# A change to a kernel

A Trainium2 kernel in raw Bass. Each change is traced through the code before it is run; then its result is given, and at the end why.

## The inputs

From the reference program:

~~~python
D_MODEL = 1024
BATCH = 1
SEQ = 1024
DEPTH = 1
DEC_BATCH = 1
DEC_SEQ = 32
PAST_LEN = 2048
CHUNK = 64
N_META = 16
Q_BLOCK = 128
EPS = 1e-6
NEG = -1e30
MLA_HEADS = 8
QK_NOPE = 64
QK_ROPE = 32
V_DIM = 64
Q_LORA = 256
KV_LORA = 128
ROPE_BASE = 10000.0
ATTN_SCALE = (QK_NOPE + QK_ROPE) ** -0.5
MLA_DIM = MLA_HEADS * V_DIM
MLA_COLS = Q_LORA + KV_LORA + QK_ROPE
RWKV_HEADS = 8
RWKV_HEAD = 64
RWKV_DIM = RWKV_HEADS * RWKV_HEAD
DECAY_LORA = 64
AAA_LORA = 64
GATE_LORA = 128
LNX_EPS = 64e-5
RWKV_COLS = 3 * RWKV_DIM + DECAY_LORA + AAA_LORA + GATE_LORA
IN_COLS = MLA_COLS + RWKV_COLS
MIX_DIM = MLA_DIM + RWKV_DIM
D_FF = -(-8 * D_MODEL // (3 * 256)) * 256
kernel_name = 'hymba_mla_rwkv7_streaming_step'
~~~

## The kernel

This version passes the check below. Parts that the changes do not touch are left out, as marked.

~~~python
import numpy as np
from contextlib import ExitStack
import concourse.bass as bass
from concourse import mybir
F32 = mybir.dt.float32
ALU = mybir.AluOpType
ACT = mybir.ActivationFunctionType
AX = mybir.AxisListType
P = 128
D = 1024
KD = D // P
SEQ, META, SAMPLE, PAST = 1024, 16, 32, 2048
CHUNK = 64
TILES = SEQ // P + 1
SAMPLE_ROW = CHUNK
H = 8
NOPE, ROPE, VD = 64, 32, 64
QKD = NOPE + ROPE
# ... lines 19 to 27 left out
KEYS = META + SEQ
# ... lines 29 to 36 left out
ATTN_SCALE = float(QKD) ** -0.5
NEG = -1e30
# ... lines 39 to 48 left out
CON = {}
# ... lines 50 to 56 left out
def constants():
# ... lines 58 to 62 left out
    same = row[:, None] // CHUNK == row[None, :] // CHUNK
# ... lines 64 to 81 left out
    inv = np.float32(10000.0) ** (-np.arange(half, dtype=np.float32) / np.float32(half))
    pos = np.zeros((TILES, P), np.float32)
# ... lines 84 to 90 left out
def bcast(ap, axis, n):
    shape = list(ap.shape)
    shape.insert(axis, n)
    return ap.unsqueeze(axis).broadcast_to(shape)
def is_first(t):
    return type(t) is int and t == 0
def wait(e, sem, value):
    if type(value) is int and value <= 0:
        return
    e.wait_ge(sem, value)
class Chain:
    def __init__(self, engine, sem, per_tile):
        self.e, self.sem, self.per_tile, self.t, self.n = engine, sem, per_tile, 0, 0
    def tile(self, t):
        if self.n and self.n != self.per_tile:
            raise ValueError(f"{self.sem} counts {self.n} a tile, not {self.per_tile}")
        self.t, self.n = t, 0
    def __call__(self, ins):
        self.n += 1
        ins.then_inc(self.sem, 1)
        self.e.wait_ge(self.sem, self.t * self.per_tile + self.n)
def layer_inputs(nc, g, io, phase):
    sb, sem = phase.sb, g.sem
    pb = g.pb
# ... lines 115 to 179 left out
    def c_(name, rows=slice(0, P)):
        a, w = CON[name]
        return con[rows, a:a + w]
    ident = c_("ident")
    heads = lambda ap: ap.rearrange("p (h n) -> p h n", h=H)
    half = ROPE // 2
    names = """x_in0 x_in1 s_loaded x_scaled x_squared ssq_ps rstd_ok ip_ps p_ok sh_in lat_ssq lat_ok kr_ok latT_ps latT_ok
# ... lines 187 to 190 left out
        st_lat st_kv st_rw st_end init_ok mask_ok pe_waited sp_waited mean_ok st3_ms st3_ok st24_ms st24_ok n8_ms n8_ok v8_ms v8_ok dve_chain act_chain pool_chain dve_once act_once pool_once""".split()
    s = {n: sem(n) for n in names}
    w_piece = [sem(f"w_piece{n}") for n in range(IPC)]
# ... lines 194 to 206 left out
    def _(sp):
# ... lines 208 to 213 left out
        for dst, src in ((vec[:, :], io.vec.partition_broadcast(P)), (wq[:, :, :], io.w_q_up), (wkv[:, :], io.w_kv_up),
                         (w2a2[:, :], io.w2a2), (g2[:, :], io.g2), (SS_[:, :, :], io.state_wkv)):
            sp.dma_start(dst, src).then_inc(s["s_loaded"], 16)
        def apart():
            sp.nop().then_inc(s["sp_waited"], 1)
        def store_rw(t):
            wait(sp, s["rwT_ok"], t + 1)
            apart()
            sp.dma_start(io.rwT[:, :, bass.ds(t * P, P)], rwT[:, :, :]).then_inc(s["st_rw"], 16)
        def step(t, b, u):
# ... lines 224 to 226 left out
            if is_first(t):
                sp.wait_ge(s["init_ok"], 1)
                sp.dma_start(proj[b][P - 1:P, MLA:], proj[b][META - 1:META, MLA:]).then_inc(s["sh_in"], 16)
                sp.dma_start(sh[1:CHUNK, :], pr[0:CHUNK - 1, :]).then_inc(s["sh_in"], 16)
                sp.dma_start(sh[CHUNK + 1:, :], pr[CHUNK:P - 1, :]).then_inc(s["sh_in"], 16)
                sp.dma_start(sh[CHUNK:CHUNK + 1, :], io.state_shift).then_inc(s["sh_in"], 16)
# ... lines 233 to 246 left out
            if is_first(t):
                sp.dma_start(io.c_p[0:META, :], lat[0:META, QL:]).then_inc(s["st_lat"], 16)
                sp.dma_start(io.kr_p[0:META, :], kr[0:META, :]).then_inc(s["st_lat"], 16)
                sp.dma_start(io.c_s, lat[SAMPLE_ROW:SAMPLE_ROW + SAMPLE, QL:]).then_inc(s["st_lat"], 16)
                sp.dma_start(io.kr_s, kr[SAMPLE_ROW:SAMPLE_ROW + SAMPLE, :]).then_inc(s["st_lat"], 16)
            else:
                sp.dma_start(io.c_p[bass.ds(t * P + (META - P), P), :], lat[:, QL:]).then_inc(s["st_lat"], 16)
                sp.dma_start(io.kr_p[bass.ds(t * P + (META - P), P), :], kr[:, :]).then_inc(s["st_lat"], 16)
# ... lines 255 to 259 left out
            if is_first(t):
                sp.dma_start(io.kT[:, :, 0:META], kts[:, :, 0:META]).then_inc(s["st_kv"], 16)
                sp.dma_start(io.v[0, 0:META], vst[0:META]).then_inc(s["st_kv"], 16)
                sp.dma_start(g.v_new[:, :, :], vst[SAMPLE_ROW:SAMPLE_ROW + SAMPLE]).then_inc(s["st_kv"], 16)
            else:
                sp.dma_start(io.kT[:, :, bass.ds(t * P + (META - P), P)], kts).then_inc(s["st_kv"], 16)
                sp.dma_start(io.qT[:, :, bass.ds(t * P - P, P)], qts).then_inc(s["st_kv"], 16)
                sp.dma_start(io.v[bass.ds(t, 1)].rearrange("a p h n -> (a p) h n"), vst).then_inc(s["st_kv"], 16)
        tiles(sp, step)
        last = TILES - 1
        sp.dma_start(io.shift_p, proj[last % 2][P - 1:P, MLA:]).then_inc(s["st_end"], 16)
        sp.wait_ge(s["S_ok"], 2 * TILES)
        for out, S in ((io.wkv_s, SS_), (io.wkv_p, SP_)):
# ... lines 273 to 277 left out
        sp.wait_ge(s["st_lat"], 32 * TILES + 32)
        sp.wait_ge(s["st_kv"], 48 * TILES)
        sp.wait_ge(s["st_rw"], 16 * TILES)
    @block.tensor
    def _(pe):
        def apart():
            pe.nop().then_inc(s["pe_waited"], 1)
        def mm(out, lhsT, rhs, start=True, stop=True):
            return pe.matmul(out, lhsT, rhs, start=start, stop=stop)
        def fill(t, b, u):
            n, part = u // 2, u % 2
# ... lines 289 to 311 left out
        def step(t, b, u):
# ... lines 313 to 339 left out
            pe.transpose(pb[7][:, P:2 * P], sg[:, :], ident).then_inc(s["loraT_ps"], 1)
# ... lines 341 to 447 left out
    def _(act):
        run = Chain(act, s["act_chain"], ACT_STEPS)
        def evac(t, b, n):
            if n == 0:
                wait(act, s["rstd_ok"], t + 1)
                if not is_first(t):
                    wait(act, s["sh_in"], t * 32 + 48)
            wait(act, s["ip_ps"], t * IPC + n + 1)
            act.activation(proj[b][:, n * IPW:(n + 1) * IPW], pb[n % 2][:, 0:IPW], ACT.Copy, scale=rstd[b][:, 0:1]
                           ).then_inc(s["p_ok"], 1)
        def rw_evac(t):
            wait(act, s["rwT_ps"], t + 1)
            wait(act, s["st_rw"], t * 16)
            act.activation(rwT[:, :, :], pb[5][:, :].rearrange("p (j n) -> p j n", j=4), ACT.Copy).then_inc(s["rwT_ok"], 1)
        def step(t, b, u):
# ... lines 463 to 465 left out
            def ev(n):
# ... lines 467 to 470 left out
            run(act.activation(junk[:, 0:KVL], pr[:, QL:QL + KVL], ACT.Square, accum_out=st3[:, 1:2]))
            act.activation(junk[:, 0:ROPE], pr[:, QL + KVL:MLA], ACT.Square, accum_out=st3[:, 2:3]).then_inc(s["lat_ssq"], 1)
            ev(0)
            wait(act, s["latT_ps"], t + 1)
            act.activation(latT[:, :], pb[2][:, 0:QL + KVL], ACT.Copy).then_inc(s["latT_ok"], 1)
# ... lines 476 to 479 left out
            act.activation(lw[:, LORA:P], xm[:, 3 * RW + LORA:3 * RW + P], ACT.Copy).then_inc(s["lw_ok"], 1)
            act.activation(sg[:, :], xm[:, 3 * RW + P:], ACT.Tanh, scale=0.5).then_inc(s["sg_e"], 1)
# ... lines 482 to 488 left out
            run(act.activation(vst[:, 0:4, :], kv[0][:, :, NOPE:], ACT.Copy))
            act.activation(vst[:, 4:8, :], kv[1][:, :, NOPE:], ACT.Copy).then_inc(s["v_ok"], 1)
            ev(1)
            wait(act, s["loraT_ps"], t + 1)
            act.activation(loraT[:, :], pb[7][:, 0:2 * P], ACT.Copy).then_inc(s["loraT_ok"], 1)
            wait(act, s["z_ok"], t + 1)
            act.activation(sig[:, :], sig[:, :], ACT.Tanh, scale=0.5).then_inc(s["z_e"], 1)
            wait(act, s["a_ok_z"], t + 1)
            act.activation(aB[:, :], aB[:, :], ACT.Tanh, scale=0.5).then_inc(s["a_e"], 1)
# ... lines 498 to 500 left out
            run(act.activation(kts[:, 0:4, :], pb[3][0:QKD, :].rearrange("p (h n) -> p h n", h=4), ACT.Copy))
            act.activation(kts[:, 4:8, :], pb[4][0:QKD, :].rearrange("p (h n) -> p h n", h=4), ACT.Copy).then_inc(s["kts_ok"], 1)
            wait(act, s["qT_ps"], t + 1)
            run(act.activation(qts[:, 0:4, :], pb[5][0:QKD, :].rearrange("p (h n) -> p h n", h=4), ACT.Copy))
            last = act.activation(qts[:, 4:8, :], pb[6][0:QKD, :].rearrange("p (h n) -> p h n", h=4), ACT.Copy)
            if is_first(t):
                last.then_inc(s["act_once"], 1)
                act.wait_ge(s["act_once"], 1)
                act.activation(g.k_new[:, :, :], kts[:, :, SAMPLE_ROW:SAMPLE_ROW + SAMPLE], ACT.Copy).then_inc(s["act_once"], 1)
                last = act.activation(g.q_new[:, :, :], qts[:, :, SAMPLE_ROW:SAMPLE_ROW + SAMPLE], ACT.Copy)
            last.then_inc(s["qts_ok"], 1)
            ev(2)
            wait(act, s["cum_ps"], t + 1)
            act.activation(rR[:, :], pb[2][:, :], ACT.Exp).then_inc(s["rR_e"], 1)
            act.activation(kK[:, :], pb[2][:, :], ACT.Exp, scale=-1.0).then_inc(s["kK_e"], 1)
            act.activation(aA[:, :], pb[7][:, :], ACT.Exp).then_inc(s["aA_e"], 1)
            act.activation(pc[:, :], pb[3][:, 0:8], ACT.Exp).then_inc(s["pc_ok"], 1)
            wait(act, s["XT_ps"], t + 1)
            run(act.activation(XT[:, 0], pb[3][:, :].rearrange("p (a n) -> p a n", a=4), ACT.Copy))
            act.activation(XT[:, 1], pb[4][:, :].rearrange("p (a n) -> p a n", a=4), ACT.Copy).then_inc(s["XT_act"], 1)
            ev(3)
            wait(act, s["G_ps"], t + 1)
            wait(act, s["st_kv"], t * 48 + 48)
            run(act.activation(Lraw[:, 0::2, :], pb[5][:, 0:256].rearrange("p (h n) -> p h n", h=4), ACT.Copy))
            act.activation(Lraw[:, 1::2, :], pb[6][:, 0:256].rearrange("p (h n) -> p h n", h=4), ACT.Copy).then_inc(s["Lraw_ok"], 1)
            for i in range(n_lv):
                wait(act, s["ED_ps"], t * n_lv + i + 1)
                act.activation(Em, pb[4][:, :].rearrange("p (h n) -> p h n", h=H), ACT.Copy).then_inc(s["E_ok"], 1)
                if i == 0:
                    ev(4)
                if i == 2:
                    ev(5)
            for c in range(2):
                wait(act, s["U_ps"], t * 2 + c + 1)
                q = slice(64 * c, 64 * c + 64)
                act.activation(U[q, :], pb[2][q, :], ACT.Copy).then_inc(s["U_ok"], 1)
            wait(act, s["yc_ok"], t + 1)
            act.activation(tmp[:, :], yb[:, :], ACT.Square).then_inc(s["ysq_ok"], 1)
        for n in range(IPC):
            evac(0, 0, n)
        tiles(act, step)
        run.tile(0)
        rw_evac(TILES - 1)
    @block.gpsimd
    def _(pool):
        run = Chain(pool, s["pool_chain"], POOL_STEPS)
        tt = pool.tensor_tensor
        def rsqrt(out, ms, ok, ready, t, n):
            wait(pool, s[ready], t + 1)
            tt(out, ms, c_("minus_half")[:, 0:n], ALU.pow).then_inc(s[ok], 1)
        def scale_x(t, b, u):
# ... lines 552 to 555 left out
            tt(xt[b][:, :, :], xt[b][:, :, :], bcast(gmix[:, :], 2, P), ALU.mult).then_inc(s["x_scaled"], 1)
        def step(t, b, u):
# ... lines 558 to 575 left out
            wait(pool, s["a_ok"], t + 1)
# ... lines 577 to 584 left out
            tt(heads(kk[:, :]), heads(v), bcast(b8[:, :], 2, CHUNK), ALU.mult).then_inc(s["bonv_ok"], 1)
            wait(pool, s["Lraw_ok"], t + 1)
            n_lv = len(LEVELS)
            for i in range(n_lv):
                if i >= 2:
                    wait(pool, s["T1_ps"], t * n_lv + i - 1)
                tt(Ls[i % 2], Lraw, bcast(c_("levels")[:, i * 64:(i + 1) * 64], 1, H), ALU.mult).then_inc(s["Ls_ok"], 1)
# ... lines 592 to 603 left out
    def _(dve):
        run = Chain(dve, s["dve_chain"], DVE_STEPS)
        tt, ts, stt = dve.tensor_tensor, dve.tensor_scalar, dve.scalar_tensor_tensor
        red = lambda out, in_: dve.tensor_reduce(out, in_, AX.X, ALU.add)
        def named(ins, name, value):
            ins.then_inc(s[name], 1)
# ... lines 610 to 613 left out
        def step(t, b, u):
# ... lines 615 to 647 left out
            for i in range(2):
                run(tt(k96[:, 4 * i:4 * i + 4, 0:NOPE], kv[i][:, :, 0:NOPE], bcast(st24[:, 4 * i:4 * i + 4], 2, NOPE), ALU.mult))
            named(dve.tensor_copy(k96[:, :, NOPE:], bcast(kr[:, :], 1, H)), "k96_ok", t + 1)
# ... lines 651 to 653 left out
            for i in range(2):
                run(tt(q96[:, 4 * i:4 * i + 4, 0:NOPE], qp[i][:, :, 0:NOPE], bcast(st24[:, 8 + 4 * i:12 + 4 * i], 2, NOPE), ALU.mult))
                run(tt(q96[:, 4 * i:4 * i + 4, NOPE:], qp[i][:, :, NOPE:], bcast(st24[:, 16 + 4 * i:20 + 4 * i], 2, ROPE), ALU.mult))
            run(tt(q96[:, :, 0:NOPE], q96[:, :, 0:NOPE], bcast(g_qk[:, :], 1, H), ALU.mult))
            run(tt(q96[:, :, NOPE:], q96[:, :, NOPE:], bcast(v_("qn_rope_g"), 1, H), ALU.mult))
            rot = q96[:, :, NOPE:]
            run(tt(rope2[:, 0], rot, bcast(tb[:, 0:ROPE], 1, H), ALU.mult))
            run(tt(rope2[:, 1], rot, bcast(tb[:, ROPE:], 1, H), ALU.mult))
# ... lines 662 to 671 left out
            named(ts(aB[:, :], aB[:, :], 0.5, 0.5, ALU.mult, ALU.add), "a_ok", t + 1)
# ... lines 673 to 676 left out
            named(tt(heads(kk[:, :]), heads(kk[:, :]), bcast(n8[:, :], 2, CHUNK), ALU.mult), "kk_ok", t + 1)
# ... lines 678 to 693 left out
            named(dve.tensor_copy(XT[:, 3], pb[6][:, :].rearrange("p (a n) -> p a n", a=4)), "XT_dve", t + 1)
            wait(dve, s["G_ps"], t + 1)
            for i, bank in enumerate((7, 2)):
                g4 = pb[bank][:, :].rearrange("p (h n) -> p h n", h=4)
                run(tt(Em[:, i::2, :], g4[:, :, 0:64], bcast(c_("b_mask")[:, 0:64], 1, 4), ALU.mult))
                run(tt(GB[:, i::2, :], g4[:, :, 64:], bcast(c_("b_mask")[:, 64:], 1, 4), ALU.mult))
            named(tt(Em, Em, bcast(c_("eye"), 1, H), ALU.add), "E_ok", t * (n_lv + 1) + 1)
            run(tt(GK[:, 0::2, :], pb[3][:, :].rearrange("p (h n) -> p h n", h=4), bcast(c_("k_mask"), 1, 4), ALU.mult))
            run(tt(GK[:, 1::2, :], pb[4][:, :].rearrange("p (h n) -> p h n", h=4), bcast(c_("k_mask"), 1, 4), ALU.mult))
            wait(dve, s["Lraw_ok"], t + 1)
            run(tt(Dm, Lraw, bcast(c_("first"), 1, H), ALU.mult))
            named(tt(Dm, Dm, bcast(c_("eye"), 1, H), ALU.add), "D_ok", t * n_lv + 1)
            wait(dve, s["pc_ok"], t + 1)
            named(tt(pcm[:, :, :, :], bcast(pc[:, :].rearrange("p (j c) -> p c j", c=2), 3, 2),
                     bcast(bcast(c_("own"), 1, 4), 1, 2), ALU.mult), "gmask_ok", t + 1)
            for i in range(n_lv):
                wait(dve, s["T1_ps"], t * n_lv + i + 1)
                named(tt(T1h, pb[3][:, :].rearrange("p (h n) -> p h n", h=H), bcast(c_("eye"), 1, H), ALU.add), "T1_ok", t * n_lv + i + 1)
                wait(dve, s["ED_ps"], t * n_lv + i + 1)
                if i < n_lv - 1:
                    named(dve.tensor_copy(Dm, pb[5][:, :].rearrange("p (h n) -> p h n", h=H)), "D_ok", t * n_lv + i + 2)
            for c in range(2):
                q = slice(64 * c, 64 * c + 64)
                S = SS_ if is_first(t) and c == 1 else SP_
                wait(dve, s["SA_ps"], t * 2 + c + 1)
                named(dve.tensor_copy(SA[q, :], pb[3][q, :]), "SA_ok", t * 2 + c + 1)
                wait(dve, s["dS_ps"], t * 2 + c + 1)
                wait(dve, s["Y_ps"], t * 2 + c + 1)
                run(tt(S[:, :, :], S[:, :, :], pb[4][:, :].rearrange("p (j n) -> p j n", j=4), ALU.add))
                s8 = S[:, :, :].rearrange("p j (a n) -> p (j a) n", a=2)
                named(tt(s8, s8, bcast(pcm[:, c].rearrange("p j a -> p (j a)"), 2, CHUNK), ALU.mult), "S_ok", t * 2 + c + 1)
            y = pb[7][:, :].rearrange("p (h n) -> p h n", h=H)
            ybh = heads(yb[:, :])
            if not is_first(t):
                wait(dve, s["rwT_ps"], t)
            run(red(y8[:, :], y))
            run(ts(y8[:, :], y8[:, :], -1.0 / CHUNK, None, ALU.mult))
            named(tt(ybh, y, bcast(y8[:, :], 2, CHUNK), ALU.add), "yc_ok", t + 1)
            wait(dve, s["ysq_ok"], t + 1)
            run(red(v8[:, :], heads(tmp[:, :])))
            ts(v8[:, :], v8[:, :], 1.0 / CHUNK, LNX_EPS, ALU.mult, ALU.add).then_inc(s["v8_ms"], 1)
            wait(dve, s["v8_ok"], t + 1)
            run(tt(ybh, ybh, bcast(v8[:, :], 2, CHUNK), ALU.mult))
            run(tt(yb[:, :], yb[:, :], v_("lnx_g"), ALU.mult))
            run(tt(yb[:, :], yb[:, :], v_("lnx_b"), ALU.add))
            wait(dve, s["bonv_ok"], t + 1)
            run(tt(yb[:, :], yb[:, :], kk[:, :], ALU.add))
            wait(dve, s["gate_ps"], t + 1)
            named(tt(yb[:, :], yb[:, :], pb[6][:, :], ALU.mult), "rw_ok", t + 1)
        dve.wait_ge(s["s_loaded"], 16 * 8)
        tt(g_qk[:, :], v_("qn_nope_g"), v_("kn_nope_g"), ALU.mult).then_inc(s["dve_once"], 1)
        dve.wait_ge(s["dve_once"], 1)
        row_rms(0, 0)
        tiles(dve, step)
        run.tile(0)
def credit(e, sem, n):
    for _ in range(n):
        e.nop().then_inc(sem, 1)
# ... lines 752 to 847 stand in the diff
                pe.wait_ge(s["mt_ok"], t - 1)
# ... lines 849 to 883 stand in the diff
    def _(pool):
        pool.wait_ge(s["ms2"], 1)
# ... lines 886 to 916 stand in the diff
        dve.wait_ge(s["rw_in"], 48)
        for t in range(QT_N + 1):
            if t < QT_N:
                dve.tensor_scalar(attn[:, t, :], attn[:, t, :], norm[:, t:t + 1], None, ALU.mult).then_inc(s["scaled"], 1)
            if t:
                dve.wait_ge(s["mt_ps"], t)
                dve.tensor_tensor(g.mixT[:, 0:4, (t - 1) * P:t * P], pb[6 + (t - 1) % 2][:, :].rearrange("p (j n) -> p j n", j=4),
                                  bcast(g_attn[:, :], 2, P), ALU.mult).then_inc(s["mt_ok"], 1)
def sample_attention(nc, g, io, phase):
    sb, sem, pb, con = phase.sb, g.sem, g.pb, g.con
    CT = PAST // P
    ALL = PAST + SAMPLE
    cT = [sb(f"cT{i}", [P, P]) for i in range(2)]
    krc = [sb(f"krc{i}", [P, ROPE]) for i in range(2)]
    sq = sb("sq", [P, H, NOPE])
    r8 = sb("r8", [P, 8])
    k96 = sb("k96c", [P, H, QKD])
    kTc = [sb(f"kTc{i}", [QKD, H, P]) for i in range(2)]
    vc = sb("vc", [P, CT, H * VD])
    sc = sb("sc", [P, 2, ALL])
    pTc = sb("pTc", [P, CT + 1, P])
    top = sb("topc", [P, 2])
    total = sb("totalc", [P, 2])
    osn = sb("osn", [P, 2, VD])
    at_s = sb("at_s", [SAMPLE, H * VD])
    junk = sb("junkc", [SAMPLE, H * VD])
    norm = sb("normc", [SAMPLE, 1])
    g_attn = sb("g_attnc", [P, 4])
    ident = con[:, CON["ident"][0]:CON["ident"][0] + P]
    minus_half = con[:, CON["minus_half"][0]:CON["minus_half"][0] + 8]
    s = {n: sem("c_" + n) for n in """in0 in1 g_in kv_ps sq_ok v_ok red_ok ms_ok r_ok k_a k_b k96_ok kT_ps kT_a kT_b sc_ps sc_ok
        waited new_ps new_ok top1 top_ok p_ok tr_ps ev0 ev1 o_ps l_ok osn_ok at_in asq_ok am_ok ar_ok as_ok at_ps at_ok""".split()}
    block = phase.block()
    def cache_tiles(e, step):
        step(0, 0, 0)
        step(1, 1, 0)
        with e.Fori(1, CT // 2 - 1) as i:
            step(i * 2, 0, i)
            step(i * 2 + 1, 1, i)
        step(CT - 2, 0, CT // 2 - 1)
        step(CT - 1, 1, CT // 2 - 1)
    @block.sync
    def _(sp):
        sp.dma_start(g_attn[:, :], io.g_attn).then_inc(s["g_in"], 16)
        def step(u, b, i):
            if not (type(u) is int and u < 2):
                wait(sp, s["kv_ps"], u - 1)
                wait(sp, s["k96_ok"], u - 1)
                sp.nop().then_inc(s["waited"], 1)
            sp.dma_start(cT[b][:, :], io.cache_c[bass.ds(u, 1)].rearrange("a c n -> (a c) n")).then_inc(s[f"in{b}"], 16)
            sp.dma_start(krc[b][:, :], io.cache_kr[bass.ds(u, 1)].rearrange("a n d -> (a n) d")).then_inc(s[f"in{b}"], 16)
        step(0, 0, 0)
        step(1, 1, 0)
        with sp.Fori(1, CT // 2) as i:
            step(i * 2, 0, i)
            step(i * 2 + 1, 1, i)
        sp.wait_ge(s["osn_ok"], 2)
        for h in range(H):
            sp.dma_start(at_s[:, h * VD:(h + 1) * VD], osn[32 * (h % 4):32 * (h % 4) + 32, h // 4, :]).then_inc(s["at_in"], 16)
    @block.tensor
    def _(pe):
        def kv(u, b, i):
            pe.wait_ge(s[f"in{b}"], i * 32 + 32)
            if not (type(u) is int and u < 2):
# ... lines 981 to 985 left out
        def step(u, b, i):
            if not (type(u) is int and u == CT - 1):
                kv(u + 1, 1 - b, i + b)
            wait(pe, s["k96_ok"], u + 1)
            if not (type(u) is int and u == 0):
                wait(pe, s["kT_a"], u)
                wait(pe, s["kT_b"], u)
            for h in range(H):
                last = pe.transpose(pb[4 + h // 4][0:QKD, h % 4 * P:(h % 4 + 1) * P], k96[:, h, :], ident)
# ... lines 995 to 1009 left out
        for f in range(2):
            pe.wait_ge(s["p_ok"], f + 1)
            for a in range(0, CT + 1, 4):
                if n >= 2:
                    pe.wait_ge(s[f"ev{n % 2}"], n // 2)
                for x in range(a, min(a + 4, CT + 1)):
                    w = P if x < CT else SAMPLE
                    last = pe.transpose(pb[4 + n % 2][0:w, (x - a) * P:(x - a + 1) * P], sc[:, f, x * P:x * P + w], ident)
                last.then_inc(s["tr_ps"], 1)
                n += 1
            for k in (n - 2, n - 1):
                pe.wait_ge(s[f"ev{k % 2}"], k // 2 + 1)
            for h in range(4 * f, 4 * f + 4):
                a = 32 * (h % 4)
                for x in range(CT):
                    pe.matmul(pb[f][a:a + 32, 0:VD], pTc[:, x, a:a + 32], vc[:, x, h * VD:(h + 1) * VD], start=x == 0, stop=False)
                last = pe.matmul(pb[f][a:a + 32, 0:VD], pTc[0:SAMPLE, CT, a:a + 32], g.v_new[:, h, :], start=False, stop=True)
            last.then_inc(s["o_ps"], 1)
        pe.wait_ge(s["as_ok"], 1)
        for j in range(4):
            last = pe.transpose(pb[6][:, j * SAMPLE:(j + 1) * SAMPLE], at_s[:, j * P:(j + 1) * P], ident[0:SAMPLE, 0:SAMPLE])
        last.then_inc(s["at_ps"], 1)
    def four(bank):
        return bank.rearrange("p (h n) -> p h n", h=4)
    @block.scalar
    def _(act):
        def step(u, b, i):
            wait(act, s["kv_ps"], u + 1)
            if not (type(u) is int and u == 0):
                wait(act, s["red_ok"], u)
            for a in range(2):
                act.activation(sq[:, 4 * a:4 * a + 4, :], four(pb[2 * b + a][:, :])[:, :, 0:NOPE], ACT.Square).then_inc(s["sq_ok"], 1)
            for a in range(2):
                act.activation(vc[:, bass.ds(u, 1), 256 * a:256 * a + 256].rearrange("p u (h n) -> p (u h) n", h=4),
                               four(pb[2 * b + a][:, :])[:, :, NOPE:], ACT.Copy).then_inc(s["v_ok"], 1)
            wait(act, s["kT_ps"], u + 1)
            act.activation(kTc[b][:, 0:4, :], pb[4][0:QKD, :].rearrange("p (h n) -> p h n", h=4), ACT.Copy).then_inc(s["kT_a"], 1)
        cache_tiles(act, step)
        for f in range(2):
            act.wait_ge(s["top_ok"], 1)
            act.activation(sc[:, f, :], sc[:, f, :], ACT.Exp, bias=top[:, f:f + 1], scale=ATTN_SCALE,
                           accum_out=total[:, f:f + 1]).then_inc(s["p_ok"], 1)
        act.wait_ge(s["at_in"], 16 * H)
        act.activation(junk[:, :], at_s[:, :], ACT.Square, accum_out=norm[:, 0:1]).then_inc(s["asq_ok"], 1)
    @block.gpsimd
    def _(pool):
        def step(u, b, i):
            wait(pool, s["ms_ok"], u + 1)
            pool.tensor_tensor(r8[:, :], r8[:, :], minus_half, ALU.pow).then_inc(s["r_ok"], 1)
# ... lines 1059 to 1062 left out
    def _(dve):
        def step(u, b, i):
            wait(dve, s["sq_ok"], u * 2 + 2)
            dve.tensor_reduce(r8[:, :], sq[:, :, :], AX.X, ALU.add).then_inc(s["red_ok"], 1)
            wait(dve, s["red_ok"], u + 1)
            dve.tensor_scalar(r8[:, :], r8[:, :], 1.0 / NOPE, EPS, ALU.mult, ALU.add).then_inc(s["ms_ok"], 1)
            wait(dve, s["kT_ps"], u)
            dve.tensor_copy(k96[:, :, NOPE:], bcast(krc[b][:, :], 1, H)).then_inc(s["k_a"], 1)
            wait(dve, s["v_ok"], u * 2 + 2)
            wait(dve, s["r_ok"], u + 1)
            dve.tensor_tensor(k96[:, 0:4, 0:NOPE], four(pb[2 * b][:, :])[:, :, 0:NOPE], bcast(r8[:, 0:4], 2, NOPE), ALU.mult
                              ).then_inc(s["k_b"], 1)
            dve.tensor_tensor(k96[:, 4:8, 0:NOPE], four(pb[2 * b + 1][:, :])[:, :, 0:NOPE], bcast(r8[:, 4:8], 2, NOPE), ALU.mult
                              ).then_inc(s["k96_ok"], 1)
            wait(dve, s["kT_ps"], u + 1)
            dve.tensor_copy(kTc[b][:, 4:8, :], pb[5][0:QKD, :].rearrange("p (h n) -> p h n", h=4)).then_inc(s["kT_b"], 1)
            wait(dve, s["sc_ps"], u + 1)
            dve.tensor_copy(sc[:, :, bass.ds(u * P, P)], pb[6][:, 0:2 * P].rearrange("p (f n) -> p f n", f=2)).then_inc(s["sc_ok"], 1)
# ... lines 1081 to 1085 left out
        dve.tensor_reduce(top[:, :], sc[:, :, :], AX.X, ALU.max).then_inc(s["top1"], 1)
        dve.wait_ge(s["top1"], 1)
        dve.tensor_scalar(top[:, :], top[:, :], -ATTN_SCALE, None, ALU.mult).then_inc(s["top_ok"], 1)
        n = 0
        for f in range(2):
            for a in range(0, CT + 1, 4):
                dve.wait_ge(s["tr_ps"], n + 1)
                if f:
                    dve.wait_ge(s["o_ps"], 1)
                m = min(4, CT - a)
                if m:
                    ins = dve.tensor_copy(pTc[:, a:a + m, :], pb[4 + n % 2][:, 0:m * P].rearrange("p (x n) -> p x n", n=P))
                else:
                    ins = dve.tensor_copy(pTc[0:SAMPLE, CT, :], pb[4 + n % 2][0:SAMPLE, 0:P])
                ins.then_inc(s[f"ev{n % 2}"], 1)
                n += 1
        dve.wait_ge(s["p_ok"], 2)
        dve.reciprocal(total[:, :], total[:, :]).then_inc(s["l_ok"], 1)
        dve.wait_ge(s["l_ok"], 1)
        for f in range(2):
            dve.wait_ge(s["o_ps"], f + 1)
            dve.tensor_scalar(osn[:, f, :], pb[f][:, 0:VD], total[:, f:f + 1], None, ALU.mult).then_inc(s["osn_ok"], 1)
# ... lines 1108 to 1113 left out
        dve.tensor_tensor(g.mixT[:, 0:4, SEQ:], pb[6][:, 0:P].rearrange("p (j n) -> p j n", j=4),
                          bcast(g_attn[:, :], 2, SAMPLE), ALU.mult).then_inc(s["at_ok"], 1)
def output_projection(nc, g, io, phase):
    sb, sem, pb, con = phase.sb, g.sem, g.pb, g.con
# ... lines 1118 to 1125 left out
    ident = con[:, CON["ident"][0]:CON["ident"][0] + P]
    minus_half = con[:, CON["minus_half"][0]:CON["minus_half"][0] + TT_]
    g_ffn = sb("g_ffn", [P, KD])
    s = {n: sem("o_" + n) for n in """x_in in0 in1 waited zero ps_done h_ok sq_ok acc_ok ssq_ps ms_ok r_ok diag_ok rb_ps rb_ok u_ok""".split()}
    block = phase.block()
    @block.sync
    def _(sp):
        def load(u, b):
            sp.dma_start(wo[b][:, :, :], io.w_out[bass.ds(u, 1)].rearrange("a p k n -> (a p) k n")).then_inc(s[f"in{b}"], 16)
        load(0, 0)
        load(1, 1)
        sp.dma_start(g.hT[:, :, :], io.x_cols.rearrange("k p n -> p k n")).then_inc(s["x_in"], 16)
        sp.dma_start(g_ffn[:, :], io.g_ffn).then_inc(s["x_in"], 16)
        with sp.Fori(1, KD // 2) as i:
            for b in range(2):
                sp.wait_ge(s["ps_done"], i * 6 - 3 * (2 - b) + 3)
                sp.nop().then_inc(s["waited"], 1)
                load(i * 2 + b, b)
        sp.wait_ge(s["x_in"], 32)
    @block.tensor
    def _(pe):
        with pe.Fori(0, KD // 2) as i:
# ... lines 1148 to 1157 left out
        for t, w in enumerate(width):
# ... lines 1159 to 1161 left out
        for t, w in enumerate(width):
# ... lines 1163 to 1165 left out
    def _(pool):
        pool.wait_ge(s["ms_ok"], 2)
        pool.tensor_tensor(row_ms[:, :], row_ms[:, :], minus_half, ALU.pow).then_inc(s["r_ok"], 1)
    @block.vector
    def _(dve):
        credit(dve, s["h_ok"], 6)
# ... lines 1172 to 1176 left out
        with dve.Fori(0, KD // 2) as i:
            for b in range(2):
                u = i * 2 + b
                for n in range(3):
                    c = slice(n * TN, (n + 1) * TN)
                    dve.wait_ge(s["ps_done"], u * 3 + n + 1)
                    h = g.hT[:, bass.ds(u, 1), c].rearrange("p a n -> p (a n)")
                    dve.tensor_tensor(h, pb[3 * b + n][:, 0:TN], h, ALU.add).then_inc(s["h_ok"], 1)
                dve.wait_ge(s["h_ok"], u * 3 + 9)
                h = g.hT[:, bass.ds(u, 1), :].rearrange("p a n -> p (a n)")
                dve.tensor_tensor(hsq[:, :], h, h, ALU.mult).then_inc(s["sq_ok"], 1)
                dve.wait_ge(s["sq_ok"], u + 1)
# ... lines 1189 to 1192 left out
        dve.tensor_scalar(row_ms[:, 0:full], pb[6][:, 0:full], 1.0 / D, EPS, ALU.mult, ALU.add).then_inc(s["ms_ok"], 1)
        dve.tensor_scalar(row_ms[0:width[-1], full:], pb[6][0:width[-1], full:TT_], 1.0 / D, EPS, ALU.mult, ALU.add
                          ).then_inc(s["ms_ok"], 1)
        dve.wait_ge(s["r_ok"], 1)
        for t in range(TT_):
            dve.tensor_scalar(diag[:, t, :], ident, row_ms[:, t:t + 1], None, ALU.mult).then_inc(s["diag_ok"], 1)
# ... lines 1199 to 1206 left out
def ffn_up(nc, g, io, phase):
    sb, sem, pb = phase.sb, g.sem, g.pb
# ... lines 1209 to 1211 left out
    s = {n: sem("u_" + n) for n in "in0 in1 waited g_ps u_ps th_ok t_ok hid_ok".split()}
    block = phase.block()
    @block.sync
    def _(sp):
        def load(u, b):
            sp.dma_start(wg[b][:, :, :], io.w_gate[bass.ds(u, 1)].rearrange("a p k n -> (a p) k n")).then_inc(s[f"in{b}"], 16)
            sp.dma_start(wu[b][:, :, :], io.w_up[bass.ds(u, 1)].rearrange("a p k n -> (a p) k n")).then_inc(s[f"in{b}"], 16)
        load(0, 0)
        load(1, 1)
        with sp.Fori(1, FB // 2) as i:
            for b in range(2):
                sp.wait_ge(s["u_ps"], i * 6 - 6 + 3 * (b + 1))
                sp.nop().then_inc(s["waited"], 1)
                load(i * 2 + b, b)
    @block.tensor
    def _(pe):
# ... lines 1228 to 1239 left out
    def _(act):
        with act.Fori(0, FB // 2) as i:
            for b in range(2):
                for n in range(3):
                    m = 3 * b + n
                    act.wait_ge(s["g_ps"], i * 6 + m + 1)
                    act.activation(th[n][:, :], pb[n][:, 0:TN], ACT.Tanh, scale=0.5).then_inc(s["th_ok"], 1)
    @block.vector
    def _(dve):
# ... lines 1249 to 1259 left out
def ffn_down(nc, g, io, phase):
    sb, sem, pb = phase.sb, g.sem, g.pb
    wd = [sb(f"wd{i}", [P, FB, P]) for i in range(2)]
    y = [g.mixT[:, i, :] for i in range(2)]
    s = {n: sem("d_" + n) for n in "in0 in1 waited ps_done y_ok y_out0 y_out1".split()}
    block = phase.block()
    @block.sync
    def _(sp):
        def load(u, b):
            sp.dma_start(wd[b][:, :, :], io.w_down[bass.ds(u, 1)].rearrange("a p k n -> (a p) k n")).then_inc(s[f"in{b}"], 16)
# ... lines 1270 to 1273 left out
        def store(i, b):
            sp.wait_ge(s["y_ok"], i * 6 + 3 * (b + 1) + 6)
            sp.nop().then_inc(s["waited"], 1)
            sp.dma_start(io.y[bass.ds(i * 2 + b, 1)].rearrange("a p n -> (a p) n"), y[b]).then_inc(s[f"y_out{b}"], 16)
# ... lines 1278 to 1286 left out
    def _(pe):
# ... lines 1288 to 1297 left out
    def _(dve):
        credit(dve, s["y_ok"], 6)
        with dve.Fori(0, KD // 2) as i:
            for b in range(2):
                u = i * 2 + b
                dve.wait_ge(s[f"y_out{b}"], i * 16 + 1)
                for n in range(3):
                    c = slice(n * TN, (n + 1) * TN)
                    dve.wait_ge(s["ps_done"], u * 3 + n + 1)
                    dve.tensor_tensor(y[b][:, c], pb[3 * b + n][:, 0:TN],
                                      g.hT[:, bass.ds(u, 1), c].rearrange("p a n -> p (a n)"), ALU.add).then_inc(s["y_ok"], 1)
# ... lines 1309 to 1315 left out
    def sb(self, name, shape):
        return self.ctx.enter_context(self.nc.sbuf_tensor(name, shape, F32))
# ... lines 1318 to 1321 left out
def nc_bank_run(g, first, n):
    return g.psum[:, 512 * first:512 * (first + n)]
def hybrid_layer(nc, io):
    with ExitStack() as ctx:
        g = Shared()
        taken = []
        def take(name):
            taken.append(nc.alloc_semaphore(name=name))
            return taken[-1]
        g.sem = take
        psum = ctx.enter_context(nc.psum_tensor("psum", [P, 8 * 512], F32))
        g.psum = psum
        g.pb = [psum[:, 512 * i:512 * (i + 1)] for i in range(8)]
        g.con = ctx.enter_context(nc.sbuf_tensor("con", [P, CONS], F32))
# ... lines 1336 to 1353 left out
def kernel(**inputs):
# ... lines 1355 to 1358 left out
    rows = np.zeros((TILES * P, D), np.float32)
# ... lines 1360 to 1394 left out
    io = Shared()
    arrays = {}
    io.x_tiles = None
# ... lines 1398 to 1416 left out
~~~

## The check

Each version is built for the chip and then run in the instruction-level simulator with its race detector on. The run must end, and the outputs must be finite and agree with the reference within bounds. A version can fail by a data race, a semaphore race, a deadlock, NaN or inf, wrong values, a read of memory that it has not written, or a refusal by the build. The simulator fills memory that was never written with NaN and refuses most reads of bytes that still belong to an earlier tile.

## Change 1, to the kernel above

~~~diff
--- before.py
+++ after.py
@@ -752,96 +752,122 @@
 def prompt_attention(nc, g, io, phase):
     sb, sem, pb, con = phase.sb, g.sem, g.pb, g.con
     QT_N = SEQ // P
-    qT = [sb(f"qT{i}", [QKD, SEQ]) for i in range(2)]
-    kT = [sb(f"kT{i}", [QKD, KEYS]) for i in range(2)]
-    vh = [sb(f"vh{i}", [P, TILES, VD]) for i in range(2)]
-    prob = [sb(f"prob{i}", [P, KEYS]) for i in range(2)]
-    pT = [sb(f"pT{i}", [P, TILES, P]) for i in range(2)]
+    qT = [sb(f"qT{i}", [P, SEQ]) for i in range(2)]
+    kT = [sb(f"kT{i}", [P, KEYS]) for i in range(2)]
+    vh = [sb(f"vh{i}", [P, TILES, VD + 1]) for i in range(2)]
+    at = [sum(SEQ - P * j for j in range(kt)) for kt in range(QT_N + 1)]
+    pT = sb("pT", [P, at[-1]])
+    pM = sb("pM", [META, SEQ])
     attn = sb("attn", [P, QT_N, MLA_OUT])
-    first_half = sb("first_half", [1, P])
-    neg_row = sb("neg_row", [1, CHUNK])
-    top = [sb(f"top{i}", [P, 1]) for i in range(2)]
-    total = [sb(f"total{i}", [P, 1]) for i in range(2)]
+    part = sb("part", [P, QT_N, 4])
+    neg_max = sb("neg_max", [P, QT_N])
+    inv = sb("inv", [P, QT_N])
     norm = sb("norm", [P, QT_N])
     junk = sb("junk2", [P, MLA_OUT])
     g_attn = sb("g_attn", [P, 4])
     ident = con[:, CON["ident"][0]:CON["ident"][0] + P]
     minus_half = con[:, CON["minus_half"][0]:CON["minus_half"][0] + QT_N]
-    ps = [nc_bank_run(g, 0, 3), nc_bank_run(g, 3, 3)]
-    steps = [(b, t) for b in range(2) for t in range(QT_N, 0, -1)]
-    N = len(steps)
-    groups, first_group = [], []
-    for k, (b, t) in enumerate(steps):
-        first_group.append(len(groups))
-        groups += [(k, list(range(a, min(a + 4, t)))) for a in range(0, t, 4)] + [(k, None)]
-    first_group.append(len(groups))
-    G2 = len(groups) // 2
-    s = {n: sem("a_" + n) for n in """in0 in1 rw_in consts s_ps top_raw top_ok prob_ok tr_ps ev0 ev1 o_ps recip o_ok
-        sq_ok ms ms2 ms_ok scaled mt_ps mt_ok""".split()}
+    units_b = [(kt, a, min(512, SEQ - a)) for kt in [None, *range(QT_N)] for a in range((kt or 0) * P, SEQ, 512)]
+    units_a = []
+    for t in range(QT_N):
+        w = META + (t + 1) * P
+        n = -(-w // 512)
+        cuts = [w * j // n for j in range(n + 1)]
+        units_a += [(t, j, cuts[j], cuts[j + 1], j == n - 1) for j in range(n)]
+    NB, NA, NR = len(units_b), len(units_a), 2
+    RING = 6
+    bank_b = [pb[u % RING] for u in range(NB)]
+    bank_a = [pb[(NB + u) % RING] for u in range(NA)]
+    bank_r = [pb[(NB + NA + u) % RING] for u in range(NR)]
+    assert (NB + NA + NR) % RING == 0
+    parts_out = [(QT_N // 2, QT_N, 7), (0, QT_N // 2, 6)]
+    s = {n: sem("a_" + n) for n in """qk_in0 qk_in1 v_in0 v_in1 rw_in waited fixed b_ps b_ok a_ps a_ok max_ok neg_ok r_ps r_ok
+        pv_ps inv_ok o_ok sq_ok ms2 ms_ok scaled mt_ps mt_ok part_ok""".split()}
     block = phase.block()
+    def before(pos, head):
+        pos, head = (pos - RING, head) if pos >= RING else (pos - RING + NB + NA + NR, head - 1)
+        if pos < NB:
+            return s["b_ok"], head * NB + pos + 1
+        if pos < NB + NA:
+            return s["a_ok"], (head + 1) * NA + (pos - NB) + 1
+        return s["r_ok"], (head + 1) * NR + (pos - NB - NA) + 1
     @block.sync
     def _(sp):
-        def load(i, b):
+        def load_qk(i, b):
             head = i * 2 + b
-            for dst, src in ((qT[b][:, :], io.qT[:, bass.ds(head, 1), :].rearrange("d h n -> d (h n)")),
-                             (kT[b][:, :], io.kT[:, bass.ds(head, 1), :].rearrange("d h n -> d (h n)")),
-                             (vh[b][:, 1:, :], io.v[1:, :, bass.ds(head, 1), :].rearrange("t p h d -> p t (h d)")),
-                             (vh[b][0:META, 0, :], io.v[0, 0:META, bass.ds(head, 1), :].rearrange("p h d -> p (h d)"))):
-                sp.dma_start(dst, src).then_inc(s[f"in{b}"], 16)
-        load(0, 0)
-        load(0, 1)
+            sp.dma_start(qT[b][0:QKD, :], io.qT[:, bass.ds(head, 1), :].rearrange("d h n -> d (h n)")).then_inc(s[f"qk_in{b}"], 16)
+            sp.dma_start(kT[b][0:QKD, :], io.kT[:, bass.ds(head, 1), :].rearrange("d h n -> d (h n)")).then_inc(s[f"qk_in{b}"], 16)
+        def load_v(i, b):
+            head = i * 2 + b
+            sp.dma_start(vh[b][:, 1:, 0:VD], io.v[1:, :, bass.ds(head, 1), :].rearrange("t p h d -> p t (h d)")).then_inc(s[f"v_in{b}"], 16)
+            sp.dma_start(vh[b][0:META, 0, 0:VD], io.v[0, 0:META, bass.ds(head, 1), :].rearrange("p h d -> p (h d)")).then_inc(s[f"v_in{b}"], 16)
+        for b in range(2):
+            load_qk(0, b)
+        for b in range(2):
+            load_v(0, b)
         sp.dma_start(g_attn[:, :], io.g_attn).then_inc(s["rw_in"], 16)
         sp.dma_start(g.mixT[:, 4:, 0:SEQ], io.rwT[:, :, P:]).then_inc(s["rw_in"], 16)
         sp.dma_start(g.mixT[:, 4:, SEQ:], io.rwT[:, :, SAMPLE_ROW:SAMPLE_ROW + SAMPLE]).then_inc(s["rw_in"], 16)
         with sp.Fori(0, H // 2 - 1) as i:
             for b in range(2):
-                sp.wait_ge(s["o_ps"], i * N + (b + 1) * QT_N + 2)
-                sp.nop().then_inc(s["consts"], 1)
-                load(i + 1, b)
+                sp.wait_ge(s["b_ps"], (i * 2 + b + 1) * NB)
+                sp.nop().then_inc(s["waited"], 1)
+                load_qk(i + 1, b)
+                sp.wait_ge(s["pv_ps"], (i * 2 + b) * 2 + 2)
+                sp.nop().then_inc(s["waited"], 1)
+                load_v(i + 1, b)
         sp.wait_ge(s["rw_in"], 48)
     @block.tensor
     def _(pe):
-        credit(pe, s["o_ps"], 2)
-        pe.wait_ge(s["top_raw"], 2)
-        with pe.Fori(0, H // 2) as i:
-            def scores(k):
-                b, t = steps[k]
-                w = META + t * P
-                if t == QT_N:
-                    pe.wait_ge(s[f"in{b}"], i * 64 + 64)
-                pe.wait_ge(s["o_ok"], i * N + k + 1)
-                q = qT[b][:, (t - 1) * P:t * P]
-                for a in range(0, w, 512):
-                    e = min(a + 512, w)
-                    hidden = w - CHUNK
-                    cuts = [(max(a, hidden), e)] if e > hidden else []
-                    last = pe.matmul(ps[k % 2][:, a:e], q, kT[b][:, a:e], start=True, stop=not cuts)
-                    for x, y in cuts:
-                        last = pe.matmul(ps[k % 2][:, x:y], first_half[:, :], neg_row[:, 0:y - x], start=False, stop=True)
-                last.then_inc(s["s_ps"], 1)
-            scores(0)
-            for k, (b, t) in enumerate(steps):
-                if k + 1 < N:
-                    scores(k + 1)
-                pe.wait_ge(s["prob_ok"], i * N + k + 1)
-                for n in range(first_group[k], first_group[k + 1]):
-                    bank, tiles_ = pb[6 + n % 2], groups[n][1]
-                    pe.wait_ge(s[f"ev{n % 2}"], i * G2 + n // 2 + 1)
-                    if tiles_ is None:
-                        last = pe.transpose(bank[0:META, 0:P], prob[k % 2][:, 0:META], ident)
-                    else:
-                        for x, kt in enumerate(tiles_):
-                            a = META + kt * P
-                            last = pe.transpose(bank[:, x * P:(x + 1) * P], prob[k % 2][:, a:a + P], ident)
-                    last.then_inc(s["tr_ps"], 1)
-                out = ps[k % 2][:, 1100:1100 + VD]
-                n1 = first_group[k + 1]
-                for n in (n1 - 2, n1 - 1):
-                    pe.wait_ge(s[f"ev{n % 2}"], i * G2 + n // 2 + 2)
-                for kt in range(t):
-                    pe.matmul(out, pT[k % 2][:, kt, :], vh[b][:, 1 + kt, :], start=kt == 0, stop=False)
-                pe.matmul(out, pT[k % 2][0:META, TILES - 1, :], vh[b][0:META, 0, :], start=False, stop=True
-                          ).then_inc(s["o_ps"], 1)
+        def unit_a(b, u):
+            t, _, x, y, _ = units_a[u]
+            pe.matmul(bank_a[u][:, 0:y - x], qT[b][0:QKD, t * P:(t + 1) * P], kT[b][0:QKD, x:y], start=True, stop=True
+                      ).then_inc(s["a_ps"], 1)
+        def rows(head, b):
+            pe.wait_ge(s["neg_ok"], head + 1)
+            for u in range(NR):
+                pe.wait_ge(*before(NB + NA + u, head - 1))
+                for x in range(4):
+                    last = pe.transpose(bank_r[u][0:1, x * P:(x + 1) * P], neg_max[:, 4 * u + x:4 * u + x + 1], ident)
+                last.then_inc(s["r_ps"], 1)
+        def head_steps(i, b, more):
+            head = i * 2 + b
+            pe.wait_ge(s["r_ok"], head * NR + NR)
+            for u, (kt, a, n) in enumerate(units_b):
+                pe.wait_ge(*before(u, head))
+                m = META if kt is None else P
+                k = kT[b][:, 0:META] if kt is None else kT[b][:, META + kt * P:META + (kt + 1) * P]
+                pe.matmul(bank_b[u][0:m, 0:n], k, qT[b][:, a:a + n], start=True, stop=True).then_inc(s["b_ps"], 1)
+            if more:
+                pe.wait_ge(s[f"qk_in{1 - b}"], (i + b) * 32 + 32)
+                for u in range(NA):
+                    pe.wait_ge(*before(NB + u, head))
+                    unit_a(1 - b, u)
+            pe.wait_ge(s["b_ok"], head * NB + NB)
+            pe.wait_ge(s[f"v_in{b}"], i * 32 + 32)
+            for j, (t0, t1, bank) in enumerate(parts_out):
+                pe.wait_ge(s["o_ok"], head * 2 + j + 1)
+                for t in range(t0, t1):
+                    out = pb[bank][:, (t - t0) * (VD + 1):(t - t0 + 1) * (VD + 1)]
+                    for kt in range(t + 1):
+                        x = at[kt] + (t - kt) * P
+                        pe.matmul(out, pT[:, x:x + P], vh[b][:, 1 + kt, :], start=kt == 0, stop=False)
+                    last = pe.matmul(out, pM[:, t * P:(t + 1) * P], vh[b][0:META, 0, :], start=False, stop=True)
+                last.then_inc(s["pv_ps"], 1)
+                if more and j == 0:
+                    rows(head + 1, 1 - b)
+        pe.wait_ge(s["fixed"], 6)
+        pe.wait_ge(s["qk_in0"], 32)
+        for u in range(NA):
+            if u >= RING:
+                pe.wait_ge(s["a_ok"], u - RING + 1)
+            unit_a(0, u)
+        rows(0, 0)
+        with pe.Fori(0, H // 2 - 1) as i:
+            for b in range(2):
+                head_steps(i, b, True)
+        head_steps(H // 2 - 1, 0, True)
+        head_steps(H // 2 - 1, 1, False)
         for t in range(QT_N):
             pe.wait_ge(s["scaled"], t + 1)
             if t >= 2:
@@ -849,35 +875,35 @@
             for j in range(4):
                 last = pe.transpose(pb[6 + t % 2][:, j * P:(j + 1) * P], attn[:, t, j * P:(j + 1) * P], ident)
             last.then_inc(s["mt_ps"], 1)
-    def evac(e, copy, i, n):
-        k, tiles_ = groups[n]
-        e.wait_ge(s["tr_ps"], i * (2 * G2) + n + 1)
-        e.wait_ge(s["o_ps"], i * N + k + 1)
-        if tiles_ is None:
-            ins = copy(pT[k % 2][0:META, TILES - 1, :], pb[6 + n % 2][0:META, 0:P])
-        else:
-            ins = copy(pT[k % 2][:, tiles_[0]:tiles_[0] + len(tiles_), :],
-                       pb[6 + n % 2][:, 0:len(tiles_) * P].rearrange("p (a n) -> p a n", n=P))
-        ins.then_inc(s[f"ev{n % 2}"], 1)
     @block.scalar
     def _(act):
-        credit(act, s["ev1"], 1)
-        with act.Fori(0, H // 2) as i:
-            def exps(k):
-                t = steps[k][1]
-                act.wait_ge(s["top_ok"], i * N + k + 1)
-                act.wait_ge(s["o_ok"], i * N + k + 1)
-                act.activation(prob[k % 2][:, 0:META + t * P], ps[k % 2][:, 0:META + t * P], ACT.Exp, bias=top[k % 2][:, 0:1],
-                               scale=ATTN_SCALE, accum_out=total[k % 2][:, 0:1]).then_inc(s["prob_ok"], 1)
-            exps(0)
-            for k in range(N):
-                for n in range(first_group[k], first_group[k + 1]):
-                    if n % 2:
-                        evac(act, lambda out, in_: act.activation(out, in_, ACT.Copy), i, n)
-                if k + 1 < N:
-                    exps(k + 1)
+        def rows(head, b):
+            for u in range(NR):
+                act.wait_ge(s["r_ps"], head * NR + u + 1)
+                act.activation(qT[b][QKD:QKD + 1, u * 512:(u + 1) * 512], bank_r[u][0:1, :], ACT.Copy).then_inc(s["r_ok"], 1)
+        def head_steps(i, b, more):
+            head = i * 2 + b
+            for u, (kt, a, n) in enumerate(units_b):
+                act.wait_ge(s["b_ps"], head * NB + u + 1)
+                if kt is None:
+                    act.activation(pM[:, a:a + n], bank_b[u][0:META, 0:n], ACT.Exp, scale=ATTN_SCALE).then_inc(s["b_ok"], 1)
+                    continue
+                x, skip = at[kt] + a - kt * P, 0
+                if a == kt * P:
+                    skip = CHUNK
+                    act.activation(pT[0:CHUNK, x:x + skip], bank_b[u][0:CHUNK, 0:skip], ACT.Exp, scale=ATTN_SCALE)
+                act.activation(pT[:, x + skip:x + n], bank_b[u][:, skip:n], ACT.Exp, scale=ATTN_SCALE).then_inc(s["b_ok"], 1)
+            if more:
+                rows(head + 1, 1 - b)
+        act.wait_ge(s["fixed"], 6)
+        rows(0, 0)
+        with act.Fori(0, H // 2 - 1) as i:
+            for b in range(2):
+                head_steps(i, b, True)
+        head_steps(H // 2 - 1, 0, True)
+        head_steps(H // 2 - 1, 1, False)
         for t in range(QT_N):
-            act.wait_ge(s["o_ok"], N * (H // 2) + 2)
+            act.wait_ge(s["o_ok"], 2 * H + 2)
             act.activation(junk[:, :], attn[:, t, :], ACT.Square, accum_out=norm[:, t:t + 1]).then_inc(s["sq_ok"], 1)
             act.wait_ge(s["sq_ok"], t + 1)
     @block.gpsimd
@@ -886,31 +912,48 @@
         pool.tensor_tensor(norm[:, :], norm[:, :], minus_half, ALU.pow).then_inc(s["ms_ok"], 1)
     @block.vector
     def _(dve):
-        credit(dve, s["ev0"], 1)
+        def maxima(head):
+            for u, (t, slot, x, y, end) in enumerate(units_a):
+                dve.wait_ge(s["a_ps"], head * NA + u + 1)
+                w = y - x - (CHUNK if end else 0)
+                last = dve.tensor_reduce(part[:, t, slot:slot + 1], bank_a[u][:, 0:w], AX.X, ALU.max)
+                if end:
+                    last = dve.tensor_reduce(part[CHUNK:P, t, 3:4], bank_a[u][CHUNK:P, w:y - x], AX.X, ALU.max)
+                last.then_inc(s["a_ok"], 1)
+            dve.wait_ge(s["a_ok"], head * NA + NA)
+            dve.tensor_reduce(neg_max[:, :], part[:, :, :], AX.X, ALU.max).then_inc(s["max_ok"], 1)
+            dve.wait_ge(s["max_ok"], head + 1)
+            dve.tensor_scalar(neg_max[:, :], neg_max[:, :], -1.0, None, ALU.mult).then_inc(s["neg_ok"], 1)
+        def head_steps(i, b, more):
+            head = i * 2 + b
+            if more:
+                maxima(head + 1)
+            for j, (t0, t1, bank) in enumerate(parts_out):
+                out = pb[bank][:, 0:(t1 - t0) * (VD + 1)].rearrange("p (t d) -> p t d", d=VD + 1)
+                dve.wait_ge(s["pv_ps"], head * 2 + j + 1)
+                dve.reciprocal(inv[:, t0:t1], out[:, :, VD:].rearrange("p t d -> p (t d)")).then_inc(s["inv_ok"], 1)
+                dve.wait_ge(s["inv_ok"], head * 2 + j + 1)
+                dve.tensor_tensor(attn[:, t0:t1, bass.ds(head * VD, VD)], out[:, :, 0:VD], bcast(inv[:, t0:t1], 2, VD), ALU.mult
+                                  ).then_inc(s["o_ok"], 1)
+        for b in range(2):
+            dve.memset(qT[b][QKD:P, :], 0.0).then_inc(s["fixed"], 1)
+            dve.memset(kT[b][QKD:P, :], 0.0).then_inc(s["fixed"], 1)
+        dve.wait_ge(s["fixed"], 4)
+        for b in range(2):
+            dve.memset(kT[b][QKD:QKD + 1, :], 1.0)
+            dve.memset(vh[b][:, :, VD:], 1.0)
+        for kt in range(QT_N):
+            last = dve.memset(pT[CHUNK:P, at[kt]:at[kt] + CHUNK], 0.0)
+        last.then_inc(s["fixed"], 2)
         credit(dve, s["o_ok"], 2)
-        dve.memset(first_half[:, CHUNK:], 0.0)
-        dve.memset(first_half[:, 0:CHUNK], 1.0).then_inc(s["top_raw"], 1)
-        dve.memset(neg_row[:, :], NEG).then_inc(s["top_raw"], 1)
-        with dve.Fori(0, H // 2) as i:
-            def maxima(k):
-                t = steps[k][1]
-                dve.wait_ge(s["s_ps"], i * N + k + 1)
-                dve.tensor_reduce(top[k % 2][:, :], ps[k % 2][:, 0:META + t * P], AX.X, ALU.max).then_inc(s["ms"], 1)
-                dve.wait_ge(s["ms"], i * N + k + 1)
-                dve.tensor_scalar(top[k % 2][:, :], top[k % 2][:, :], -ATTN_SCALE, None, ALU.mult).then_inc(s["top_ok"], 1)
-            maxima(0)
-            for k, (b, t) in enumerate(steps):
-                if k + 1 < N:
-                    maxima(k + 1)
-                for n in range(first_group[k], first_group[k + 1]):
-                    if n % 2 == 0:
-                        evac(dve, dve.tensor_copy, i, n)
-                dve.wait_ge(s["prob_ok"], i * N + k + 1)
-                dve.reciprocal(total[k % 2][:, :], total[k % 2][:, :]).then_inc(s["recip"], 1)
-                dve.wait_ge(s["recip"], i * N + k + 1)
-                dve.wait_ge(s["o_ps"], i * N + k + 3)
-                dve.tensor_scalar(attn[:, t - 1, bass.ds((i * 2 + b) * VD, VD)], ps[k % 2][:, 1100:1100 + VD],
-                                  total[k % 2][:, 0:1], None, ALU.mult).then_inc(s["o_ok"], 1)
+        dve.memset(part[:, :, :], -3.0e38).then_inc(s["part_ok"], 1)
+        dve.wait_ge(s["part_ok"], 1)
+        maxima(0)
+        with dve.Fori(0, H // 2 - 1) as i:
+            for b in range(2):
+                head_steps(i, b, True)
+        head_steps(H // 2 - 1, 0, True)
+        head_steps(H // 2 - 1, 1, False)
         dve.wait_ge(s["sq_ok"], QT_N)
         dve.tensor_scalar(norm[:, :], norm[:, :], 1.0 / MLA_OUT, EPS, ALU.mult, ALU.add).then_inc(s["ms2"], 1)
         dve.wait_ge(s["ms_ok"], 1)
~~~

### Trace

1. The diff, hunk by hunk.
- Buffers: `qT`, `kT` grow to 128 partitions; `vh` gains column 64; new `pT`, `pM`, `part`, `neg_max`, `inv`; `prob`, `top`, `total`, `first_half`, `neg_row` go.
- Units: `units_b`, `units_a`, `NR`; ring over banks 0-5; outputs in banks 7, 6; new semaphores; `before`.
- Sync: loads split into `qk_in`, `v_in`; waits on `b_ps`, `pv_ps`.
- Tensor: `unit_a`, `rows`, `head_steps`, prologue.
- `evac` removed with its `tr_ps`, `o_ps` waits. Scalar: `rows`, Exp into `pT`, `pM`; final `o_ok` wait.
- Vector: `maxima`, normalisation, memsets on `fixed`, `part_ok`.

2. Counts. `units_b`: None gives a = 0, 512 (2); kt 0..3 start at 0, 128, 256, 384 (2 each, 8); kt 4..7 one each (4). NB = 14. `units_a`: w = 144, 272, 400 (1 each), 528, 656, 784, 912 (2 each), 1040 (3). NA = 14. 14+14+2 = 30, divisible by 6, so the assert holds. Cuts for 1040: 0, 346, 693, 1040, each under 512. `at[-1]` = 4608.

3. Space per partition: qT 8192, kT 8320, vh 2·9·65·4 = 4680, pT 18432, pM 4096, attn 16384 if `MLA_OUT` is 512. Removed: old prob 8320, old pT 9216. Growth is about 5 KiB; the shared allocations are left out, so no total is formed.

4. Prologue ring. Unit_a u uses bank (14+u)%6; u ≥ 6 waits `a_ok ≥ u-5`, the reader of the same bank. `rows(0,0)` calls `before(28,-1)`: pos 22, `a_ok ≥ 0·14+8+1 = 9`; bank_r[0] = 4, bank_a[8] = 22%6 = 4. For u=1: `a_ok ≥ 10`, bank 5. Both match.

5. Head ring. Head 0, u=0: pos 24, head -1, `a_ok ≥ 11`; bank_a[10] = 0 = bank_b[0]. u=4: pos 28, `r_ok ≥ 1`, bank 4. u=6: `b_ok ≥ 1`. A units: pos 14 gives `b_ok ≥ 9`, bank_b[8] = 2 = bank_a[0]. pos 20 gives `a_ok ≥ 14+1`, the first unit of head 1's maxima. `rows(1)` passes head 0: `a_ok ≥ 14+9 = 23`. Head 7, u=0: `a_ok ≥ 7·14+11 = 109`, and eight `maxima` calls give 112. All reachable.

6. Can two engines meet in one bank? Each ring slot has one reader, and the signal rides on its last instruction: the second Exp carries `b_ok`, the second reduce carries `a_ok`. The Trainium skill, "PSUM — Partial Sum Buffer", states that the ScalarE and VectorE queues are strict FIFO and that matmuls complete in program order. The unsignalled first instruction only reads the bank and writes a region disjoint from its neighbour's. Banks 7 and 6: PE waits `o_ok ≥ head·2+j+1`; with 2 credits, head 1, j=0 waits for 3, the first real increment, head 0's bank-7 read. After the loop PE waits `scaled`, which follows `sq_ok` and `o_ok ≥ 18`. Closed.

7. Deadlock? PE head h: B units, A units, PV j=0, `rows(h+1)`, PV j=1. DVE: `maxima(h+1)` gives `neg_ok = h+2`, then waits `pv_ps`. Scalar: Exps, then `r_ps ≥ (h+1)·2+1`. `o_ok ≥ 2h+1` comes from DVE's previous head, ahead of `maxima`. No cycle among these. Sync, i=0, b=0: `b_ps ≥ 14`, load head 2 q/k, `pv_ps ≥ 2`, load v; b=1: `b_ps ≥ 28`. PE head 1 wants `qk_in0 ≥ 64`, issued after `b_ps ≥ 14`. PE head 2 wants `qk_in1 ≥ (1+0)·32+32 = 64`, issued after `b_ps ≥ 28`. Head 6 wants `qk_in1 ≥ 128`, four loads of 32. The chain always advances.

8. Shared DMA semaphores: every wait is for the full total of both transfers. Can the next pair fill the count early? Head 2's `load_qk` issues after `b_ps ≥ 14`, which follows PE's `qk_in0 ≥ 32`. `load_v` follows `pv_ps ≥ 2`, behind `v_in0 ≥ 32`. No early fill. `waited` is never waited on. `fixed`: DVE waits 4 before the `+2`, others wait 6, the final total. `o_ok`: credits are nops on the sequencer; Scalar's 18 is the total.

9. Overwrites of q/k/v. The DMA writes partitions 0:96 after head h's last B matmul; the A matmuls on that buffer are earlier in PE order. Row 96 of `qT[b]`: Scalar writes after `r_ps`, which follows the B matmuls of head h-2 in PE order; PE reads after `r_ok ≥ head·2+2`. A units read only `0:QKD`. The memsets cover 96:128, disjoint from the DMA; `vh` column 64 is disjoint from `0:VD`.

10. First writers. `kT` row 96 is zeroed, then `wait_ge(fixed, 4)`, then set to 1.0, so that write-after-write is ordered. The 1.0 memsets carry no increment; the last `pT` memset, behind them in the VectorE FIFO, carries `+2`. `vh[b][:, :, VD:]` covers all partitions; tile 0 is read only at `0:META`. `pT`: the diagonal block's 64:128 × first 64 columns are zeroed once; Exp writes `0:CHUNK` there and all partitions from `skip`. kt=0: units a=0 and 512 cover 0:1024. `part` is filled before `maxima(0)`. `neg_max` and `inv` are written before use. No unwritten read.

11. Overwrite of `pT` by head h+1 against head h's PV reads: Scalar waits `b_ps` of head h+1, whose matmul comes after PV j=1 in PE order, so completion order covers it. PV reads wait `b_ok ≥ head·14+14`.

12. Same-engine hazards on VectorE. `part` writes then read: `a_ok` wait. `neg_max` reduce then scale: `max_ok`. Next head's `part` writes against the earlier reduce: `max_ok` was waited. `neg_max` rewrite against PE's transposes: `maxima(h+2)` waits `a_ps` from matmuls after `rows(h+1)`. `inv[:, 4:8]` rewrite against the previous head's multiply: the reciprocal waits `pv_ps ≥ 2h+1`, behind PE's `o_ok ≥ 2h+1`, that multiply. Ordered.

13. Values. Transposed score = k·q + 1·(-max_q); rows 97:128 are zero. Exp with `ATTN_SCALE` gives the softmax numerator. Mask: queries 0:64 of a tile must not see keys 64:128; those are the zeroed entries. The hidden scores in PSUM are never exponentiated. Maxima: first half excludes the last 64 columns, second half adds them in slot 3; slots used are at most 2. `pT` index `at[kt]+(t-kt)·P` matches the write offset. The ones column gives the sum. Transpose x of unit u lands at query tile 4u+x.

14. Legality. PV outputs: 4·65 = 260 fp32 in one bank; groups run one after another, each opening with `start=True`, which clears bits and not data. A 65-column moving operand and a [128,1] transpose to [1,128] fit the array. Scalar reads PSUM partition 0 and writes partition 96, a quadrant start; whether the build accepts that shift for ScalarE, the Trainium skill does not say. Memsets start at 96 and 64. Loop expressions in `before` are linear in i.

15. Weighing. No certain fault was found. The riskiest new access is the row-96 write into `qT[b]`, closed by `act.wait_ge(s["r_ps"], ...)` before and `pe.wait_ge(s["r_ok"], head * NR + NR)` after. Remaining doubt lies in the unsignalled memsets and the partition-shifted copy. The forecast is a pass.

Verdict before the run: it passes the check (chance of passing: 70 in 100).

### Result

The version passed the check.

## Why change 1 passed

A near version failed with a data race:

~~~text
RaceCondition: Serialization hazard (Pool instruction with Q7 core 0 writing SBUF partitions 96-111 then Pool instruction with Q7 core 6 writing SBUF partitions 96-111): the earlier instruction is Pool instruction #201 and engine Pool is only synchronized with Pool instructions through #200 when the current instruction issues; two Q7 cores both reading, or both writing, the same 16 SBUF partitions at the same time can corrupt data and hang the Pool engine (seen on trn2 hardware). Make the Pool engine wait for the earlier instruction's completion before it issues the current one.
Earlier instruction:
[cut]
~~~

From that version to this one:

~~~diff
--- before.py
+++ after.py
@@ -909,14 +909,4 @@
     @block.gpsimd
     def _(pool):
-        for b in range(2):
-            pool.memset(qT[b][QKD:P, :], 0.0).then_inc(s["fixed"], 1)
-            pool.memset(kT[b][QKD:P, :], 0.0).then_inc(s["fixed"], 1)
-        pool.wait_ge(s["fixed"], 4)
-        for b in range(2):
-            pool.memset(kT[b][QKD:QKD + 1, :], 1.0)
-            pool.memset(vh[b][:, :, VD:], 1.0)
-        for kt in range(QT_N):
-            last = pool.memset(pT[CHUNK:P, at[kt]:at[kt] + CHUNK], 0.0)
-        last.then_inc(s["fixed"], 2)
         pool.wait_ge(s["ms2"], 1)
         pool.tensor_tensor(norm[:, :], norm[:, :], minus_half, ALU.pow).then_inc(s["ms_ok"], 1)
@@ -946,4 +936,14 @@
                 dve.tensor_tensor(attn[:, t0:t1, bass.ds(head * VD, VD)], out[:, :, 0:VD], bcast(inv[:, t0:t1], 2, VD), ALU.mult
                                   ).then_inc(s["o_ok"], 1)
+        for b in range(2):
+            dve.memset(qT[b][QKD:P, :], 0.0).then_inc(s["fixed"], 1)
+            dve.memset(kT[b][QKD:P, :], 0.0).then_inc(s["fixed"], 1)
+        dve.wait_ge(s["fixed"], 4)
+        for b in range(2):
+            dve.memset(kT[b][QKD:QKD + 1, :], 1.0)
+            dve.memset(vh[b][:, :, VD:], 1.0)
+        for kt in range(QT_N):
+            last = dve.memset(pT[CHUNK:P, at[kt]:at[kt] + CHUNK], 0.0)
+        last.then_inc(s["fixed"], 2)
         credit(dve, s["o_ok"], 2)
         dve.memset(part[:, :, :], -3.0e38).then_inc(s["part_ok"], 1)
~~~

The easiest place to break is the block of unsignalled setup memsets. After `wait_ge(s["fixed"], 4)` come `memset(kT[b][QKD:QKD + 1, :], 1.0)`, `memset(vh[b][:, :, VD:], 1.0)` and eight `pT` memsets; only the last carries `then_inc(s["fixed"], 2)`.

The near version ran them on Pool. The message reports Q7 core 0, then core 6, writing partitions 96-111 with no wait between. Cores count from the operand's start partition. The `kT` memset starts at 96, so core 0 writes it. The `vh` memset starts at 0, so core 6 covers 6·16 = 96 to 111. The message does not name the pair, but the code fixes it: the zeroing memsets at 96 are waited for, the `pT` memsets start at 64 and reach 96 to 111 with core 2, and only the `vh` memsets start at 0. The rule comes from the message: two cores both reading, or both writing, the same 16 partitions need the earlier instruction's completion first; here the tensors differ. The Trainium skill, "GPSIMD Engine Reference", likewise states that consecutive Pool instructions are no barrier between cores.

The passing version issues the same lines as `dve.memset`. The Q7 cores belong to Pool, so the reported hazard cannot arise on VectorE, whose queue is in order as step 6 states. These memsets read nothing and write disjoint bytes. The one overlap, `kT` row 96 zeroed and then set to 1.0, is ordered by `dve.wait_ge(s["fixed"], 4)`. TensorE and ScalarE wait for 4 + 2 = 6. On the chip: not run.

The trace in hindsight. Step 10 decided it: it checked the `fixed` wait and the unsignalled memsets on VectorE, though it did not say why the engine matters. Step 15 ranked the row-96 copy as riskiest; the near version broke at the memsets, its second doubt.

Step 14 is incomplete: "Memsets start at 96 and 64" leaves out the `vh` and `part` memsets, which start at partition 0.

The result settles that the build accepts the ScalarE copy from partition 0 to 96, that space suffices, and that the detector accepts the memsets. Step 3 guessed `MLA_OUT` as 512 and lacked the shared allocations.

To carry over. When a change adds a run of setup memsets with one increment on the last, check the engine: on Pool, count cores from each operand's start partition and look for two different cores on the same 16 partitions with no completion wait between them.
